# A change to a kernel

A Trainium2 kernel in Tile. Each change is traced through the code before it is run; then its result is given, and at the end why.

## The inputs

From the reference program:

~~~python
D_MODEL = 1024
BATCH = 1
SEQ = 256
DEPTH = 1
RET_HEADS = 8
RET_DK = 64
RET_DV = 128
RET_CHUNK = 128
DIFF_HEADS = 8
DIFF_DK = 64
DIFF_DV = 2 * DIFF_DK
Q_BLOCK = 128
EPS = 1e-6
RET_QK = RET_HEADS * RET_DK
RET_V = RET_HEADS * RET_DV
DIFF_QK = DIFF_HEADS * 2 * DIFF_DK
DIFF_V = DIFF_HEADS * DIFF_DV
IN_SPLITS = (RET_QK, RET_QK, RET_V, RET_V, DIFF_QK, DIFF_QK, DIFF_V, DIFF_V, D_MODEL, D_MODEL)
N_IN = 2 * RET_QK + 2 * RET_V + 2 * DIFF_QK + 2 * DIFF_V + 2 * D_MODEL
DEPTH_2 = 2
N_A = DEPTH_2 // 2
N_B = DEPTH_2 - N_A
N_HEADS = 16
HEAD_DIM = D_MODEL // N_HEADS
D_FF = 2816
CONV_WIDTH = 31
RMS_EPS = 1e-6
LN_EPS = 1e-5
HALF_STEP = 0.5
_drawn_inputs = setup_inputs
def setup_inputs(seed=0):
    out = dict(first_inputs(seed))
    for name, value in second_inputs(seed + 1).items():
        if name != "x":
            out[name + "_2"] = value
    return out
def setup_inputs(seed=0):
    import zlib
    import numpy as np
    out = dict(_drawn_inputs(seed))
    spreads = {}
    factors = {'ret_norm_g': 8.0,
     'diff_q_norm_g': 8.0,
     'diff_k_norm_g': 8.0,
     'diff_lq1': 200.0,
     'diff_lk1': 46.352,
     'diff_lq2': 8.0,
     'diff_lk2': 8.0,
     'diff_sub_norm_g': 8.0,
     'ffn1_norm_2': 5.305,
     'mix_norm_2': 4.666,
     'ffn2_norm_2': 6.256,
     'conv_b_pw1_2': 32.222,
     'conv_b_dw_2': 22.959,
     'conv_ln_g_2': 19.764,
     'conv_ln_b_2': 39.9,
     'conv_b_pw2_2': 28.198,
     'kv_norm_2': 18.5,
     'final_norm_2': 25.778}
    for name, (base, spread) in spreads.items():
        noise = np.random.default_rng([zlib.crc32(name.encode()), seed]).standard_normal(out[name].shape)
        drawn = base * np.exp(spread * noise) if base else spread * noise
        out[name] = __import__('jax').numpy.asarray(drawn.astype(out[name].dtype))
    for name, factor in factors.items():
        out[name] = (out[name] * factor).astype(out[name].dtype)
    return out
~~~

## The kernel

This version passes the check below. Parts that the changes do not touch are left out, as marked.

~~~python
from contextlib import ExitStack
import numpy as np
import concourse.bass as bass
import concourse.tile as tile
from concourse import mybir
F32 = mybir.dt.float32
F32R = mybir.dt.float32r
AF = mybir.ActivationFunctionType
ALU = mybir.AluOpType
AX = mybir.AxisListType
P = 128
S = 256
D = 1024
KD = D // P
DFF = 2816
KF = DFF // P
FSPLIT = (0, 8, 15, 22)
TAPS = 31
PAD = TAPS - 1
EPS = 1e-6
LN_EPS = 1e-5
# ... lines 22 to 27 stand in the diff
    ("b_pw1", 16), ("b_dw", 8), ("ln_g", 8), ("ln_b", 8), ("b_pw2", 8), ("w_dw", 8 * TAPS),
]
PCOL = {}
NPC = 0
# ... lines 32 to 86 stand in the diff
        self.q = list(gens)
    def add(self, g):
        self.q.append(g)
    def tick(self):
        for g in list(self.q):
            try:
                next(g)
            except StopIteration:
                self.q.remove(g)
    def drain(self):
        while self.q:
            self.tick()
def block_kernel(tc, A, out, taps=None):
    nc = tc.nc
    taps = taps or {}
    es = ExitStack()
    with es:
        body(es, tc, nc, A, out, taps)
# ... lines 105 to 113 stand in the diff
    psc = es.enter_context(tc.tile_pool(name="psc", bufs=2, space=PSUM))
    pat = es.enter_context(tc.tile_pool(name="pat", bufs=2, space=PSUM))
    psm = es.enter_context(tc.tile_pool(name="psm", bufs=1, space=PSUM))
    es.enter_context(tc.manual_schedule())
    def tap(name, t, shape):
        if name in taps:
            nc.sync.dma_start(out=taps[name], in_=t)
    w_in = A["w_in"]
    order = []
    for seg, n in (("qd", 8), ("kd", 8)):
        o = {"qd": 24, "kd": 32}[seg]
        order += [w_in[o + i] for i in range(n)]
    order += [A["w_vd"][i] for i in range(8)]
    order += [w_in[i] for i in range(0, 8)]
    order += [A["w_vr"][i] for i in range(8)]
    order += [w_in[48 + i] for i in range(8)]
    order += [w_in[16 + i] for i in range(8)]
    order += [w_in[56 + i] for i in range(8)]
    order += [w_in[64 + i] for i in range(8)]
    order += [A["w_do"][i] for i in range(8)]
    order += [A["w_ro"][i] for i in range(8)]
    order += [A["w_out"][i] for i in range(8)]
    def ffn_order(nm, l):
        o = []
        for f in range(KF):
            o += [A[nm + "g"][l, f], A[nm + "u"][l, f]]
        for n in range(KD):
            o += [A[nm + "d"][l, n][:, a:b, :] for a, b in zip(FSPLIT, FSPLIT[1:])]
        return o
    order += ffn_order("f1", 0)
    for c in range(KD):
        order += [A["w_p1"][c], A["w_p1"][8 + c]]
    order += [A["w_p2"][c] for c in range(KD)]
# ... lines 147 to 168 stand in the diff
    def cc(name):
        o, n = CCOL[name]
        return cst[:, o:o + n]
    ident = cc("ident")
    ones = const.tile([P, P], F32, name="ones")
    nc.vector.memset(ones, 1.0)
    epst = const.tile([P, 2], F32, name="epst")
    nc.vector.memset(epst[:, 0:1], EPS)
    nc.vector.memset(epst[:, 1:2], LN_EPS)
    zsel = const.tile([P, 64], F32, name="zsel")
# ... lines 179 to 181 left out
    zone = const.tile([P, 16], F32, name="zone")
    nc.gpsimd.memset(zone, 0.0)
    nc.gpsimd.memset(zone[:, 7:8], 1.0)
    ident_r = const.tile([P, P], F32R, name="ident_r")
    def mm(o, l, r, start, stop, **kw):
        nc.tensor.matmul(o, l, r, start=start, stop=stop, **kw)
    def mm3(o, wh, wl, xh, xl, start, stop, **kw):
        mm(o, wh, xh, start, False, **kw)
        mm(o, wh, xl, False, False, **kw)
        mm(o, wl, xh, False, stop, **kw)
    def split(dst_hi, dst_lo, src):
        nc.scalar.activation(dst_hi, src, AF.Copy)
        nc.vector.tensor_tensor(dst_lo, src, dst_hi.bitcast(F32), op=ALU.subtract)
# ... lines 195 to 204 stand in the diff
            self.x = [newx(t) for t, _, _ in targets]
# ... lines 206 to 219 stand in the diff
            elif k < KD - 1:
                sq = small.tile([P, S], F32, tag="nsq", name="nsq")
                nc.gpsimd.tensor_tensor(sq, h[k], h[k], op=ALU.mult)
                nc.gpsimd.tensor_tensor(self.acc, self.acc, sq, op=ALU.add)
# ... lines 224 to 231 stand in the diff
            nc.scalar.activation(self.R, ss[:, 0:S], AF.Sqrt, scale=1.0 / D, bias=epst[:, 0:1])
            nc.vector.reciprocal(self.R, self.R)
            self.R2 = self.R[:, None, :].to_broadcast([P, 2, S])
        def tokens(self):
            rt = pat.tile([P, 512], F32, tag="at", name="rt")
            for t in range(2):
                mm(rt[:, t:t + 1], self.R[:, t * P:(t + 1) * P], ident[:, 0:1], True, True)
# ... lines 239 to 272 stand in the diff
        return ps.rearrange("p (a b) -> p a b", a=2)
# ... lines 274 to 280 stand in the diff
                    ts = slice(t * P, (t + 1) * P)
                    mm3(ps[t], xh[k][:, ts], xl[k][:, ts], wh[:, j, :], wl[:, j, :],
                        k == 0, k == KD - 1)
            bg.tick()
        for t in range(2):
            nc.scalar.activation(dst[:, t, half_i * 512:(half_i + 1) * 512], ps[t], AF.Copy,
                                 scale=rtok[:, t:t + 1])
    def rsqrt_rows(ss, G, scale, pool):
        r = pool.tile([G, S], F32, tag="rr", name="rr")
        nc.scalar.activation(r, ss, AF.Sqrt, scale=scale, bias=epst[0:G, 0:1])
        nc.vector.reciprocal(r, r)
        rh = pool.tile([G, S], F32R, tag=f"rh{G}", name="rh")
        rl = pool.tile([G, S], F32R, tag=f"rl{G}", name="rl")
        split(rh, rl, r)
        return rh, rl
    b1 = ExitStack()
    s8 = b1.enter_context(tc.tile_pool(name="s8", bufs=8))
    at1 = b1.enter_context(tc.tile_pool(name="at1", bufs=1))
    at2 = b1.enter_context(tc.tile_pool(name="at2", bufs=2))
    def big(name, dt=F32):
        return s8.tile([P, KD, S], dt, tag="s8", name=name)
# ... lines 302 to 314 stand in the diff
        for hd in range(8):
            nc.scalar.activation(idh[:, hd, :], ident, AF.Copy, scale=2.0 ** -(hd + 1))
        sel32 = s8.tile([32, 32, 64], F32R, tag="s8", name="sel32")
        nc.scalar.activation(sel32, ident[0:32, 0:32][:, :, None].to_broadcast([32, 32, 64]), AF.Copy)
        lam = at1.tile([P, 4], F32, name="lam")
        prod = at1.tile([P, 2], F32, name="prod")
        nc.vector.tensor_tensor(prod[:, 0:1], pc("lq1"), pc("lk1"), op=ALU.mult)
        nc.vector.tensor_tensor(prod[:, 1:2], pc("lq2"), pc("lk2"), op=ALU.mult)
        lps = pat.tile([P, 512], F32, tag="at", name="lps")
        mm(lps[:, 0:2], ones, prod, True, True)
        nc.scalar.activation(lam[:, 0:2], lps[:, 0:2], AF.Exp)
        nc.vector.tensor_tensor(lam[:, 2:3], lam[:, 1:2], lam[:, 0:1], op=ALU.subtract)
        nc.vector.tensor_scalar(lam[:, 3:4], lam[:, 2:3], LAM_INIT, None, op0=ALU.subtract)
        qg = at1.tile([P, 1], F32, name="qg")
        nc.vector.tensor_scalar(qg, pc("q_g"), 0.125, None, op0=ALU.mult)
        subg = at1.tile([P, 8], F32, name="subg")
        sg0 = PCOL["sub_g"]
        nc.vector.tensor_scalar(subg, prm[:, sg0:sg0 + 8], 1.0 - LAM_INIT, None, op0=ALU.mult)
        return decay, dist_r, idh, sel32, lam, qg, subg
    qd, kd = big("qd"), big("kd")
    first = True
    for side, dst in enumerate((qd, kd)):
        for c in range(0, 8, 2):
# ... lines 338 to 343 stand in the diff
            else:
                lin2(ps, xh, xl)
            nc.vector.tensor_tensor(dst[:, c:c + 2, :], two(ps), n0.R2, op=ALU.mult)
            for j in range(2):
                sq = at2.tile([P, S], F32, tag="sq", name="sq")
                nc.gpsimd.tensor_tensor(sq, dst[:, c + j, :], dst[:, c + j, :], op=ALU.mult)
                def stat(sq=sq, g=side * 16 + 2 * (c + j)):
                    yield
                    yield
                    mm(ssd[0:32, 0:S], zsel[:, 31 - g:63 - g], sq, g == 0, g == 30)
                bg.add(stat())
        if side == 0:
            decay, dist_r, idh, sel32, lam, qg, subg = setup()
            n0.tokens()
    vd = big("vd").rearrange("p (t a) s -> p t (a s)", t=2)
    od = big("od")
    ctx = {}
# ... lines 361 to 366 left out
    def dhead(hd):
        rh, rl = ctx["rows"]
        bc = pat.tile([P, 512], F32, tag="at", name="bc")
        for side in range(2):
# ... lines 371 to 374 left out
        for side, (dst, g) in enumerate(((qd, qg[:, 0:1]), (kd, pc("k_g")))):
# ... lines 376 to 379 left out
        sc = [psc.tile([P, 512], F32, tag="sc", name="sc") for _ in range(2)]
        for j in range(2):
            pr = slice(64 * j, 64 * j + 64)
# ... lines 383 to 388 left out
        for j in range(2):
            for t in range(2):
                cs = slice(0, 256) if t == 0 else slice(256, 384)
# ... lines 392 to 398 left out
        at = at2.tile([P, 384], F32, tag="a", name="a")
        for t in range(2):
            cs = slice(0, 256) if t == 0 else slice(256, 384)
# ... lines 402 to 406 left out
        tp = pat.tile([P, 512], F32, tag="at", name="tp")
# ... lines 408 to 413 left out
        pv = pat.tile([P, 512], F32, tag="at", name="pv")
# ... lines 415 to 421 left out
        for hd in range(8):
# ... lines 423 to 439 left out
    for hf in range(2):
# ... lines 441 to 448 left out
    for hf in range(2):
        linv(xh, xl, hf, vr, n0.rtok, 4)
    bg.drain()
    orr = big("orr")
    def rhead(hd):
        pr = slice(64 * (hd % 2), 64 * (hd % 2) + 64)
        c = hd // 2
        sc = psc.tile([P, 512], F32, tag="sc", name="sc")
# ... lines 457 to 459 left out
        wt = at2.tile([P, 384], F32, tag="a", name="wt")
# ... lines 461 to 463 left out
        pv = pat.tile([P, 512], F32, tag="at", name="pv")
# ... lines 465 to 469 left out
    def head_stats(src, ss):
        for hd in range(8):
            sq = at2.tile([P, S], F32, tag="sq", name="sq")
# ... lines 473 to 477 left out
        for hd in range(8):
            bc = pat.tile([P, 512], F32, tag="at", name="bc")
# ... lines 480 to 495 left out
    ssd2 = psm.tile([P, 512], F32, tag="sm", name="ssd2")
# ... lines 497 to 501 left out
        for hd in range(8):
# ... lines 503 to 505 left out
    bg.drain()
# ... lines 507 to 513 left out
    bg.drain()
    ssr = psm.tile([P, 512], F32, tag="sm", name="ssr")
# ... lines 516 to 522 left out
    bg.drain()
    orh, orl = big("orh", F32R), big("orl", F32R)
    bg.add(gated(orr, gr, lambda hd: pc("ret_g", hd), ctx["rrows"], orh, orl))
    m = mgd
    odhs, odls = [odh[:, k, :] for k in range(8)], [odl[:, k, :] for k in range(8)]
    for c in range(0, 8, 2):
        ps = lint()
        lin2(ps, odhs, odls)
        nc.vector.tensor_tensor(m[:, c:c + 2, :], two(ps), mgd[:, c:c + 2, :], op=ALU.mult)
    bg.drain()
    orhs, orls = [orh[:, k, :] for k in range(8)], [orl[:, k, :] for k in range(8)]
    mh, ml = big("mh", F32R), big("ml", F32R)
    for c in range(0, 8, 2):
        ps = lint()
        lin2(ps, orhs, orls)
        t = at2.tile([P, 2, S], F32, tag="pt", name="gt")
        nc.vector.tensor_tensor(t, two(ps), mgr[:, c:c + 2, :], op=ALU.mult)
        nc.vector.tensor_tensor(t, t, m[:, c:c + 2, :], op=ALU.add)
# ... lines 541 to 661 stand in the diff
    ffn(n3, n4.chunk)
    for k in range(KD):
# ... lines 664 to 674 stand in the diff
    n5 = Norm([("x", "mixn", 8)])
    ffn(n4, n5.chunk)
    for k in range(KD):
        tap(f"l1f1_{k}", h[k], None)
# ... lines 679 to 783 stand in the diff
        o, n = CCOL[name]
        c[:, o:o + n] = a.reshape(P, n)
    p = np.arange(P)[:, None]
    put("ident", np.eye(P, dtype=np.float32))
    k = np.arange(S)[None, :]
    dist = P + p - k
    dist = np.where(dist >= 0, -dist.astype(np.float64), -(2.0 ** 110))
    put("dist", np.concatenate([dist, dist[:, P:]], 1))
# ... lines 792 to 798 stand in the diff
    for hd in range(8):
        rel = n - p
        dec[:, hd] = np.where(rel >= 0, np.exp(np.maximum(rel, 0) * lg[hd]), 0.0) * 0.125
    put("decay", dec)
    return c
def _lay(w):
    k, n = w.shape[-2:]
    lead = w.shape[:-2]
    w = w.reshape(*lead, k // P, P, n // P, P)
    return np.moveaxis(w, [-4, -3, -2, -1], [-2, -3, -4, -1])
def _lay_v(w):
    return w.reshape(4, 2, P, 2, 512).transpose(3, 0, 2, 1, 4).reshape(8, P, 2, 512)
def _lay_down(w):
    return w.reshape(2, KF, P, KD, P).transpose(0, 3, 2, 1, 4)
def _cols(v):
    return np.asarray(v).reshape(-1, P).T
def layout(inp):
    g = {k: np.asarray(v) for k, v in inp.items()}
    A = {}
# ... lines 818 to 835 left out
    prm = np.zeros((P, NPC), np.float32)
    def put(name, a):
        prm[:a.shape[0], PCOL[name]:PCOL[name] + a.shape[1]] = a
# ... lines 839 to 872 left out
~~~

## The check

Each version is built for the chip and then run in the instruction-level simulator with its race detector on. The run must end, and the outputs must be finite and agree with the reference within bounds. A version can fail by a data race, a semaphore race, a deadlock, NaN or inf, wrong values, a read of memory that it has not written, or a refusal by the build. The simulator fills memory that was never written with NaN and refuses most reads of bytes that still belong to an earlier tile. Tile gives a tile its slot at its first write; tiles of one tag take their slots in the order in which the code first writes them, while other ready work may be reordered; a deadlock over slots is found when the kernel is built.

## Change 1, to the kernel above

~~~diff
--- before.py
+++ after.py
@@ -22,6 +22,12 @@
 NEG = -1.0e30
 LAM_INIT = 0.2
 SLOT = KD * P
+CV_PE = (0, 0, 0, 0, 4, 25, 25, 25)
+CV_POOL = (13, 13, 13, 13, 13, 4, 4, 4)
+CV_EARLY = 60
+CV_RATE = 3
+AHEAD = (6, 4, 3)
+RINGS = (6, 5, 4)
 _PCOLS = [
     ("norm_g", 8), ("ret_g", 8), ("sub_g", 8), ("q_g", 1), ("k_g", 1), ("lq1", 1), ("lk1", 1),
     ("lq2", 1), ("lk2", 1), ("f1n", 16), ("mixn", 16), ("f2n", 16), ("kvn", 8), ("finn", 8),
@@ -32,55 +38,56 @@
 for _n, _w in _PCOLS:
     PCOL[_n] = NPC
     NPC += _w
-_CCOLS = [("ident", 128), ("dist", 384), ("tri", 128), ("smask", 384), ("decay", 8 * 256)]
+_CCOLS = [("ident", 128), ("dist", 384), ("tri", 128), ("smask", 256), ("decay", 8 * 256)]
 CCOL = {}
 NCC = 0
 for _n, _w in _CCOLS:
     CCOL[_n] = (NCC, _w)
     NCC += _w
 class Weights:
-    def __init__(self, nc, raw, hi, lo, order, ahead_dma, ahead_split):
+    def __init__(self, nc, raw, hi, lo, order, a_dma, a_hi, a_lo):
         self.nc, self.raw, self.hi, self.lo = nc, raw, hi, lo
         self.order = order
-        self.ad, self.asp = ahead_dma, ahead_split
-        self.raws, self.pairs = [], []
+        self.a_dma, self.a_hi, self.a_lo = a_dma, a_hi, a_lo
+        self.raws, self.his, self.los = [], [], []
         self.pos = 0
-    def _dma(self, i):
+    def _dma(self):
+        i = len(self.raws)
         ap = self.order[i]
         n = ap.shape[1] * ap.shape[2]
         t = self.raw.tile([P, SLOT], F32, tag="wraw", name=f"wraw{i}")
         self.nc.sync.dma_start(out=t[:, :n], in_=ap.rearrange("p a b -> p (a b)"))
-        self.raws.append(t)
-    def _split(self, i):
-        ap = self.order[i]
-        n = ap.shape[1] * ap.shape[2]
+        self.raws.append(t[:, :n])
+    def _hi(self):
+        i = len(self.his)
         r = self.raws[i]
-        h = self.hi.tile([P, SLOT], F32R, tag="whi", name=f"whi{i}")
-        l = self.lo.tile([P, SLOT], F32R, tag="wlo", name=f"wlo{i}")
-        self.nc.scalar.activation(h[:, :n], r[:, :n], AF.Copy)
-        self.nc.vector.tensor_tensor(l[:, :n], r[:, :n], h.bitcast(F32)[:, :n], op=ALU.subtract)
-        self.raws[i] = None
-        sh = dict(a=ap.shape[1])
-        self.pairs.append((
-            h[:, :n].rearrange("p (a b) -> p a b", **sh), l[:, :n].rearrange("p (a b) -> p a b", **sh)
-        ))
-    def fill(self):
+        h = self.hi.tile([P, SLOT], F32R, tag="whi", name=f"whi{i}")[:, :r.shape[1]]
+        self.nc.scalar.activation(h, r, AF.Copy)
+        self.his.append(h)
+    def _lo(self):
+        i = len(self.los)
+        r, h = self.raws[i], self.his[i]
+        l = self.lo.tile([P, SLOT], F32R, tag="wlo", name=f"wlo{i}")[:, :r.shape[1]]
+        self.nc.vector.tensor_tensor(l, r, h.bitcast(F32), op=ALU.subtract)
+        self.los.append(l)
+    def fill(self, n_dma, n_hi, n_lo):
         last = len(self.order)
-        while len(self.pairs) < min(self.pos + self.asp, last):
-            while len(self.raws) < min(len(self.pairs) + self.ad, last):
-                self._dma(len(self.raws))
-            self._split(len(self.pairs))
-        while len(self.raws) < min(len(self.pairs) + self.ad, last):
-            self._dma(len(self.raws))
-    def fill1(self):
-        while len(self.raws) < 3:
-            self._dma(len(self.raws))
-        self._split(0)
+        while True:
+            if len(self.raws) < min(n_dma, last) and len(self.raws) - len(self.los) < self.a_dma:
+                self._dma()
+            elif len(self.los) < min(n_lo, last) and len(self.los) < len(self.his):
+                self._lo()
+            elif len(self.his) < min(n_hi, last) and len(self.his) < len(self.raws):
+                self._hi()
+            else:
+                return
     def next(self):
-        self.fill()
-        w = self.pairs[self.pos]
-        self.pairs[self.pos] = None
+        i = self.pos
         self.pos += 1
+        self.fill(i + self.a_dma + self.a_lo, i + self.a_hi, i + self.a_lo)
+        sh = dict(a=self.order[i].shape[1])
+        w = [t[i].rearrange("p (a b) -> p a b", **sh) for t in (self.his, self.los)]
+        self.raws[i] = self.his[i] = self.los[i] = None
         return w
 class Rows:
     def __init__(self, gens=()):
@@ -105,9 +112,9 @@
 def body(es, tc, nc, A, out, taps):
     PSUM = bass.MemoryType.PSUM
     const = es.enter_context(tc.tile_pool(name="const", bufs=1))
-    rawp = es.enter_context(tc.tile_pool(name="rawp", bufs=5))
-    hip = es.enter_context(tc.tile_pool(name="hip", bufs=5))
-    lop = es.enter_context(tc.tile_pool(name="lop", bufs=5))
+    rawp = es.enter_context(tc.tile_pool(name="rawp", bufs=RINGS[0]))
+    hip = es.enter_context(tc.tile_pool(name="hip", bufs=RINGS[1]))
+    lop = es.enter_context(tc.tile_pool(name="lop", bufs=RINGS[2]))
     xp = es.enter_context(tc.tile_pool(name="xp", bufs=1))
     small = es.enter_context(tc.tile_pool(name="small", bufs=2))
     plin = es.enter_context(tc.tile_pool(name="plin", bufs=3, space=PSUM))
@@ -147,22 +154,20 @@
     order += ffn_order("f2", 0)
     order += [A["w_k"][c] for c in range(KD)]
     order += ffn_order("f1", 1)
-    order += [A["w_q"][c] for c in range(4)]
-    order += [A["w_v"][c] for c in range(4)]
-    order += [A["w_q"][c] for c in range(4, 8)]
-    order += [A["w_v"][c] for c in range(4, 8)]
+    order += [A["w_q"][c] for c in range(KD)]
+    order += [A["w_v"][c] for c in range(KD)]
     order += [A["w_ao"][c] for c in range(KD)]
     order += ffn_order("f2", 1)
-    W = Weights(nc, rawp, hip, lop, order, 5, 4)
+    W = Weights(nc, rawp, hip, lop, order, *AHEAD)
     h_all = xp.tile([P, KD, S], F32, name="h_all")
     h = [h_all[:, k, :] for k in range(KD)]
     prm = const.tile([P, NPC], F32, name="prm")
     nc.scalar.dma_start(out=prm, in_=A["params"])
     nc.sync.dma_start(out=h_all[:, 0:2, :], in_=A["x"][:, 0:2, :])
-    W._dma(0)
+    W._dma()
     nc.sync.dma_start(out=h_all[:, 2:8, :], in_=A["x"][:, 2:8, :])
-    cst = const.tile([P, 1024], F32, name="cst")
-    nc.gpsimd.dma_start(out=cst, in_=A["consts"][:, 0:1024])
+    cst = const.tile([P, 896], F32, name="cst")
+    nc.gpsimd.dma_start(out=cst, in_=A["consts"][:, 0:896])
     def pc(name, j=0):
         c = PCOL[name] + j
         return prm[:, c:c + 1]
@@ -195,10 +200,17 @@
     xpool = {"x": xp}
     def newx(tag):
         xp = xpool[tag]
-        return (
-            [xp.tile([P, S], F32R, tag=f"{tag}h{k}", name=f"{tag}h{k}") for k in range(KD)],
-            [xp.tile([P, S], F32R, tag=f"{tag}l{k}", name=f"{tag}l{k}") for k in range(KD)],
-        )
+        th = xp.tile([P, KD, S], F32R, tag=f"{tag}h", name=f"{tag}h")
+        tl = xp.tile([P, KD, S], F32R, tag=f"{tag}l", name=f"{tag}l")
+        return [th[:, k, :] for k in range(KD)], [tl[:, k, :] for k in range(KD)], th, tl
+    ev = Rows()
+    def post(g):
+        next(g)
+        ev.add(g)
+    def wnext():
+        w = W.next()
+        ev.tick()
+        return w
     class Norm:
         def __init__(self, targets, stats=True):
             self.targets = targets
@@ -206,14 +218,17 @@
             self.stats = stats
             self.acc = None
         def chunk(self, k):
-            for (tag, gn, gj), (xh, xl) in zip(self.targets, self.x):
-                g = pc(gn, gj + k)
-                nc.scalar.activation(xh[k], h[k], AF.Copy, scale=g)
+            post(self._chunk(k))
+        def _chunk(self, k):
+            for (tag, gn, gj), (xh, xl, _, _) in zip(self.targets, self.x):
+                nc.scalar.activation(xh[k], h[k], AF.Copy, scale=pc(gn, gj + k))
+            self._sums(k)
+            yield
+            for (tag, gn, gj), (xh, xl, _, _) in zip(self.targets, self.x):
                 nc.vector.scalar_tensor_tensor(
-                    out=xl[k], in0=h[k], scalar=g, in1=xh[k].bitcast(F32),
+                    out=xl[k], in0=h[k], scalar=pc(gn, gj + k), in1=xh[k].bitcast(F32),
                     op0=ALU.mult, op1=ALU.subtract)
-            if not self.stats:
-                return
+        def _sums(self, k):
             if k == 0:
                 self.acc = small.tile([P, S], F32, tag="nacc", name="nacc")
                 nc.gpsimd.tensor_tensor(self.acc, h[k], h[k], op=ALU.mult)
@@ -224,8 +239,9 @@
             else:
                 self.sq = small.tile([P, S], F32, tag="nsq7", name="nsq7")
                 nc.scalar.activation(self.sq, h[k], AF.Square)
+        def sums(self):
+            nc.vector.tensor_tensor(self.acc, self.acc, self.sq, op=ALU.add)
         def finish(self):
-            nc.vector.tensor_tensor(self.acc, self.acc, self.sq, op=ALU.add)
             ss = psm.tile([P, 512], F32, tag="sm", name="ss")
             mm(ss[:, 0:S], ones, self.acc, True, True)
             self.R = small.tile([P, S], F32, tag="R", name="R")
@@ -239,34 +255,38 @@
             self.rtok = const.tile([P, 2], F32, tag="rtok", name="rtok")
             nc.vector.tensor_copy(self.rtok, rt[:, 0:2])
     bg = Rows()
-    def lin1(ps, xh, xl, kn=KD):
-        wh, wl = W.next()
-        for k in range(kn):
-            mm3(ps, wh[:, k, :], wl[:, k, :], xh[k], xl[k], k == 0, k == kn - 1)
-        bg.tick()
-    def lin2(ps, xh, xl, late=False, mid=None):
+    def lin2(ps, xh, xl, late=False, hook=None):
         if late:
-            ws = [W.next(), W.next()]
-            for c in range(2):
-                wh, wl = ws[c]
-                for k in range(KD - 1):
+            ws = [wnext(), wnext()]
+            for k in range(KD):
+                for c in range(2):
+                    wh, wl = ws[c]
                     mm3(ps[:, c * S:(c + 1) * S], wh[:, k, :], wl[:, k, :], xh[k], xl[k],
-                        c == 0 and k == 0, False)
-            if mid is not None:
-                mid()
-            k = KD - 1
-            for c in range(2):
-                wh, wl = ws[c]
-                mm3(ps[:, c * S:(c + 1) * S], wh[:, k, :], wl[:, k, :], xh[k], xl[k], False, c == 1)
+                        c == 0 and k == 0, c == 1 and k == KD - 1)
             bg.tick()
             bg.tick()
         else:
             for c in range(2):
-                wh, wl = W.next()
+                wh, wl = wnext()
                 for k in range(KD):
                     mm3(ps[:, c * S:(c + 1) * S], wh[:, k, :], wl[:, k, :], xh[k], xl[k],
                         c == 0 and k == 0, c == 1 and k == KD - 1)
+                if c == 0 and hook is not None:
+                    hook()
                 bg.tick()
+    def pairs(xh, xl, n, evac, norm=None):
+        held = []
+        for i in range(n):
+            ps = lint()
+            def hook():
+                norm.finish()
+                post(evac(0, held.pop()))
+            lin2(ps, xh, xl, late=(i == 0), hook=hook if held else None)
+            if i == 0 and norm is not None:
+                held.append(ps)
+                norm.sums()
+            else:
+                post(evac(i, ps))
     def lint():
         return plin.tile([P, 512], F32, tag="lin", name="lin")
     def two(ps):
@@ -274,7 +294,7 @@
     def linv(xh, xl, half_i, dst, rtok, tiles):
         ps = [lint(), lint()]
         for kq in range(tiles):
-            wh, wl = W.next()
+            wh, wl = wnext()
             for j in range(2):
                 k = kq * 2 + j
                 for t in range(2):
@@ -302,13 +322,14 @@
     n0 = Norm([("x", "norm_g", 0)])
     for k in range(KD):
         n0.chunk(k)
+        ev.drain()
         if k == 1:
-            W.fill1()
-    xh, xl = n0.x[0]
+            W.fill(3, 1, 1)
+    xh, xl, _, _ = n0.x[0]
     def setup():
         nc.scalar.activation(ident_r, ident, AF.Copy)
         decay = at1.tile([P, 8, 256], F32, name="decay")
-        nc.gpsimd.dma_start(out=decay, in_=A["consts"][:, 1024:].rearrange("p (a b) -> p a b", a=8))
+        nc.gpsimd.dma_start(out=decay, in_=A["consts"][:, 896:].rearrange("p (a b) -> p a b", a=8))
         dist_r = at1.tile([P, 384], F32R, name="dist_r")
         nc.scalar.activation(dist_r, cc("dist"), AF.Copy)
         idh = at1.tile([P, 8, P], F32R, name="idh")
@@ -338,6 +359,7 @@
             ps = lint()
             if first:
                 lin2(ps, xh, xl)
+                n0.sums()
                 n0.finish()
                 ssd = psm.tile([P, 512], F32, tag="sm", name="ssd")
                 first = False
@@ -541,121 +563,211 @@
         split(mh[:, c:c + 2, :], ml[:, c:c + 2, :], t)
     mhs, mls = [mh[:, k, :] for k in range(8)], [ml[:, k, :] for k in range(8)]
     n1 = Norm([("x", "f1n", 0)])
-    for c in range(0, 8, 2):
-        ps = lint()
-        lin2(ps, mhs, mls, late=(c == 0))
+    def mevac(i, ps):
+        hh = h_all[:, 2 * i:2 * i + 2, :]
+        nc.vector.tensor_tensor(hh, two(ps), hh, op=ALU.add)
         for j in range(2):
-            nc.vector.tensor_tensor(h[c + j], ps[:, j * S:(j + 1) * S], h[c + j], op=ALU.add)
-            n1.chunk(c + j)
+            n1.chunk(2 * i + j)
+        yield
+    pairs(mhs, mls, 4, mevac)
     for k in range(KD):
         tap(f"b1_{k}", h[k], None)
     b1.close()
     def ffn(norm, nxt):
-        xh, xl = norm.x[0]
+        xh, xl, _, _ = norm.x[0]
         with tc.tile_pool(name="mid", bufs=1) as midp, tc.tile_pool(name="ftmp", bufs=3) as ft:
             mh, ml = [], []
-            for f in range(KF):
-                ps = lint()
-                lin2(ps, xh, xl, late=(f == 0), mid=norm.finish if f == 0 and norm.stats else None)
+            def evac(f, ps):
                 t = ft.tile([P, 2, S], F32, tag="t", name="t")
                 nc.vector.tensor_tensor(t, two(ps), norm.R2, op=ALU.mult)
                 sg = ft.tile([P, S], F32, tag="sg", name="sg")
                 nc.scalar.activation(sg, t[:, 0, :], AF.Silu)
+                yield
                 mf = ft.tile([P, S], F32, tag="mf", name="mf")
                 nc.vector.tensor_tensor(mf, sg, t[:, 1, :], op=ALU.mult)
                 a = midp.tile([P, S], F32R, name=f"mh{f}")
                 b = midp.tile([P, S], F32R, name=f"ml{f}")
-                split(a, b, mf)
                 mh.append(a)
                 ml.append(b)
+                nc.scalar.activation(a, mf, AF.Copy)
+                yield
+                nc.vector.tensor_tensor(b, mf, a.bitcast(F32), op=ALU.subtract)
+            pairs(xh, xl, KF, evac, norm if norm.stats else None)
             for n in range(KD):
                 ps = lint()
                 for f0, f1 in zip(FSPLIT, FSPLIT[1:]):
-                    wh, wl = W.next()
+                    wh, wl = wnext()
                     for f in range(f0, f1):
                         k = f - f0
                         mm3(ps[:, 0:S], wh[:, k, :], wl[:, k, :], mh[f], ml[f], f == 0, f == KF - 1)
                 nc.vector.scalar_tensor_tensor(out=h[n], in0=ps[:, 0:S], scalar=0.5, in1=h[n],
                                                op0=ALU.mult, op1=ALU.add)
                 nxt(n)
+    NPE = CV_PE
+    NPOOL = CV_POOL
+    w0 = PCOL["w_dw"]
+    def tap_w(c, j):
+        o = w0 + c * TAPS + j
+        return prm[:, o:o + 1]
+    units = [(c, j) for c in range(KD) for j in range(NPOOL[c], NPOOL[c] + NPE[c])]
+    diag = {}
+    def build_diag(pool, us):
+        dg = pool.tile([P, len(us), P], F32, name="dg")
+        for i, (c, j) in enumerate(us):
+            nc.scalar.activation(dg[:, i, :], ident, AF.Copy, scale=tap_w(c, j))
+            diag[c, j] = dg[:, i, :]
+            if i % 2:
+                yield
     def conv(norm, nxt):
-        xh, xl = norm.x[0]
+        xh, xl, _, _ = norm.x[0]
         with tc.tile_pool(name="cv", bufs=1) as cv, tc.tile_pool(name="ct", bufs=3) as ct:
             glu = [cv.tile([P, PAD + S], F32, name=f"glu{c}") for c in range(KD)]
-            y = [cv.tile([P, S], F32, name=f"y{c}") for c in range(KD)]
+            y_all = cv.tile([P, KD, S], F32, name="y_all")
+            y = [y_all[:, c, :] for c in range(KD)]
+            yp = [cv.tile([P, S], F32, name=f"yp{c}") for c in range(KD)]
             for c in range(KD):
                 nc.gpsimd.memset(glu[c][:, 0:PAD], 0.0)
-            w0 = PCOL["w_dw"]
-            def tap_w(c, j):
-                o = w0 + c * TAPS + j
-                return prm[:, o:o + 1]
-            mean = psc.tile([P, 512], F32, tag="sc", name="mean")
             om = cv.tile([P, P], F32, name="om")
             nc.vector.memset(om, 1.0 / D)
-            def conv_chunk(c):
-                nc.vector.tensor_scalar(y[c], glu[c][:, 0:S], tap_w(c, 0), pc("b_dw", c),
-                                        op0=ALU.mult, op1=ALU.add)
-                for j in range(1, TAPS):
-                    nc.vector.scalar_tensor_tensor(out=y[c], in0=glu[c][:, j:j + S], scalar=tap_w(c, j), in1=y[c],
+            banks = [psc.tile([P, 512], F32, tag="sc", name="yd") for _ in range(2)]
+            banks += [pat.tile([P, 512], F32, tag="at", name="yd") for _ in range(2)]
+            yd = [banks[c % 4][:, (c // 4) * S:(c // 4) * S + S] for c in range(KD)]
+            def win(c, j):
+                return glu[c][:, j:j + S]
+            def pool_lane():
+                for c in range(0, KD, 2):
+                    while c + 1 >= ctx["glu"]:
+                        yield
+                    for j in range(max(NPOOL[c], NPOOL[c + 1])):
+                        for d in (c, c + 1):
+                            if j >= NPOOL[d]:
+                                continue
+                            if j == 0:
+                                nc.scalar.activation(yp[d], win(d, j), AF.Identity, scale=tap_w(d, j),
+                                                     bias=pc("b_dw", d))
+                            else:
+                                pr = ct.tile([P, S], F32, tag="pr", bufs=4, name="pr")
+                                nc.scalar.activation(pr, win(d, j), AF.Copy, scale=tap_w(d, j))
+                                nc.gpsimd.tensor_tensor(yp[d], yp[d], pr, op=ALU.add)
+                                yield
+                    ctx["pool_done"] = c + 2
+            def dve_unit(c, j, first):
+                if first:
+                    nc.vector.tensor_scalar(yd[c], win(c, j), tap_w(c, j), None, op0=ALU.mult)
+                else:
+                    nc.vector.scalar_tensor_tensor(out=yd[c], in0=win(c, j), scalar=tap_w(c, j), in1=yd[c],
                                                    op0=ALU.mult, op1=ALU.add)
-                    if j % 4 == 3:
+            def merge(d):
+                nc.vector.tensor_tensor(y[d], yd[d], yp[d], op=ALU.add)
+                if NPE[d]:
+                    nc.vector.tensor_tensor(y[d], y[d], ctx["ype"][d], op=ALU.add)
+                ctx["ready"].append(d)
+            def dve_lane():
+                for c in range(0, KD, 2):
+                    while c + 1 >= ctx["glu"]:
                         yield
-                mm(mean[:, 0:S], om, y[c], c == 0, c == KD - 1)
-            def conv_all():
+                    js = [range(NPOOL[d] + NPE[d], TAPS) for d in (c, c + 1)]
+                    for i in range(max(len(js[0]), len(js[1]))):
+                        for d, r in zip((c, c + 1), js):
+                            if i < len(r):
+                                dve_unit(d, r[i], i == 0)
+                                yield
+                    if c == 4:
+                        merge(0)
+                        merge(1)
+                        yield
+            def pe_lane():
                 for c in range(KD):
-                    while c >= ctx["glu"]:
+                    if not NPE[c]:
+                        continue
+                    if c % 2 == 0 or not NPE[c - 1]:
+                        bank = lint()
+                    ps = bank[:, (c % 2) * S:(c % 2) * S + S]
+                    for i in range(NPE[c]):
+                        j = NPOOL[c] + i
+                        mm(ps, diag[c, j], win(c, j), i == 0, i == NPE[c] - 1)
                         yield
-                    yield from conv_chunk(c)
-            ctx["glu"] = 0
-            bg.add(conv_all())
-            for c in range(KD):
-                ps = lint()
-                lin2(ps, xh, xl, late=(c == 0), mid=norm.finish if c == 0 else None)
+                    ctx["ype"][c] = ps
+            ctx.update(glu=0, pool_done=0, ype={}, ready=[])
+            def lane(g, n):
+                while True:
+                    for _ in range(n):
+                        try:
+                            next(g)
+                        except StopIteration:
+                            return
+                    yield
+            bg.add(lane(pool_lane(), 3))
+            bg.add(lane(dve_lane(), CV_RATE))
+            if len(units) > CV_EARLY:
+                bg.add(build_diag(cv, units[:len(units) - CV_EARLY]))
+            def evac(c, ps):
                 t = ct.tile([P, 2, S], F32, tag="t", name="t")
                 nc.vector.tensor_tensor(t, two(ps), norm.R2, op=ALU.mult)
                 sg = ct.tile([P, S], F32, tag="sg", name="sg")
                 nc.scalar.activation(sg, t[:, 1, :], AF.Sigmoid, bias=pc("b_pw1", 8 + c))
+                yield
                 nc.vector.scalar_tensor_tensor(out=glu[c][:, PAD:], in0=t[:, 0, :], scalar=pc("b_pw1", c), in1=sg,
                                                op0=ALU.add, op1=ALU.mult)
                 ctx["glu"] = c + 1
+            pairs(xh, xl, KD, evac, norm)
+            ev.drain()
+            mean = psm.tile([P, 512], F32, tag="sm", name="mean")
+            bg.add(lane(pe_lane(), 6))
             bg.drain()
-            mn = ct.tile([P, S], F32, tag="mn", name="mn")
+            nc.scalar.preload_act_table(AF.Sqrt)
+            for c in range(2, KD):
+                merge(c)
+            for i, c in enumerate(ctx["ready"]):
+                mm(mean[:, 0:S], om, y[c], i == 0, i == KD - 1)
+            mn = ct.tile([P, S], F32, tag="mn", bufs=1, name="mn")
             nc.scalar.activation(mn, mean[:, 0:S], AF.Copy)
-            var = psc.tile([P, 512], F32, tag="sc", name="var")
-            for c in range(KD):
-                nc.vector.tensor_tensor(y[c], y[c], mn, op=ALU.subtract)
-                sq = ct.tile([P, S], F32, tag="sq", name="sq")
-                nc.scalar.activation(sq, y[c], AF.Square)
-                for t in range(2):
-                    mm(var[:, t:t + 1], sq[:, t * P:(t + 1) * P], ones[:, 0:1],
-                       c == 0 and t == 0, c == KD - 1 and t == 1)
-            r = ct.tile([P, 4], F32, tag="lr", name="lr")
-            nc.scalar.activation(r[:, 0:2], var[:, 0:2], AF.Sqrt, scale=1.0 / D, bias=epst[:, 1:2])
-            nc.vector.reciprocal(r[:, 2:4], r[:, 0:2])
-            rb = psm.tile([P, 512], F32, tag="sm", name="rb")
-            for t in range(2):
-                mm(rb[:, t * P:(t + 1) * P], r[:, 2 + t:3 + t].to_broadcast([P, P]), ident, True, True)
-            zh, zl = newx("x")
-            for c in range(KD):
-                nc.vector.tensor_tensor(y[c], y[c], rb[:, 0:S], op=ALU.mult)
-                z = ct.tile([P, S], F32, tag="z", name="z")
-                nc.scalar.activation(z, y[c], AF.Silu, scale=pc("ln_g", c), bias=pc("ln_b", c))
-                split(zh[c], zl[c], z)
+            mn2 = mn[:, None, :].to_broadcast([P, 2, S])
+            var = psm.tile([P, 512], F32, tag="sm", name="var")
             for c in range(0, KD, 2):
-                ps = lint()
-                lin2(ps, zh, zl, late=(c == 0))
+                yy = y_all[:, c:c + 2, :]
+                nc.vector.tensor_tensor(yy, yy, mn2, op=ALU.subtract)
+                sq = ct.tile([P, 2, S], F32, tag="t", name="sq")
+                nc.scalar.activation(sq, yy, AF.Square)
                 for j in range(2):
-                    n = c + j
+                    mm(var[:, 0:S], om, sq[:, j, :], c + j == 0, c + j == KD - 1)
+            r = ct.tile([P, S], F32, tag="lr", bufs=1, name="lr")
+            nc.scalar.activation(r, var[:, 0:S], AF.Sqrt, bias=epst[:, 1:2])
+            nc.scalar.preload_act_table(AF.Silu)
+            nc.vector.reciprocal(r, r)
+            r2 = r[:, None, :].to_broadcast([P, 2, S])
+            zh, zl, zh_all, zl_all = newx("x")
+            zs = []
+            for c in range(0, KD + 2, 2):
+                if c < KD:
+                    yy = y_all[:, c:c + 2, :]
+                    nc.vector.tensor_tensor(yy, yy, r2, op=ALU.mult)
+                    z = ct.tile([P, 2, S], F32, tag="t", name="z")
+                    zs.append(z)
+                    for j in range(2):
+                        nc.scalar.activation(z[:, j, :], y[c + j], AF.Silu, scale=pc("ln_g", c + j),
+                                             bias=pc("ln_b", c + j))
+                if c > 0:
+                    split(zh_all[:, c - 2:c, :], zl_all[:, c - 2:c, :], zs[c // 2 - 1])
+            def evac2(i, ps):
+                for j in range(2):
+                    n = 2 * i + j
                     nc.vector.scalar_tensor_tensor(out=h[n], in0=ps[:, j * S:(j + 1) * S], scalar=pc("b_pw2", n),
                                                    in1=h[n], op0=ALU.add, op1=ALU.add)
                     nxt(n)
+                yield
+            pairs(zh, zl, 4, evac2)
     xpool["y"] = es.enter_context(tc.tile_pool(name="yp", bufs=1))
     n2 = Norm([("x", "mixn", 0)])
+    dgs = ExitStack()
+    bg.add(build_diag(dgs.enter_context(tc.tile_pool(name="dgp", bufs=1)), units[len(units) - CV_EARLY:]))
     ffn(n1, n2.chunk)
+    bg.drain()
     for k in range(KD):
         tap(f"f1_{k}", h[k], None)
     n3 = Norm([("y", "f2n", 0)])
     conv(n2, n3.chunk)
+    dgs.close()
     for k in range(KD):
         tap(f"cv_{k}", h[k], None)
     n4 = Norm([("x", "f1n", 8), ("y", "kvn", 0)])
@@ -664,11 +776,11 @@
         tap(f"f2_{k}", h[k], None)
     kvp = es.enter_context(tc.tile_pool(name="kvp", bufs=1))
     kt = kvp.tile([P, KD, S], F32, name="kt")
-    kvh, kvl = n4.x[1]
-    for c in range(0, KD, 2):
-        ps = lint()
-        lin2(ps, kvh, kvl, late=(c == 0), mid=n4.finish if c == 0 else None)
-        nc.vector.tensor_tensor(kt[:, c:c + 2, :], two(ps), n4.R2, op=ALU.mult)
+    kvh, kvl, _, _ = n4.x[1]
+    def kevac(i, ps):
+        nc.vector.tensor_tensor(kt[:, 2 * i:2 * i + 2, :], two(ps), n4.R2, op=ALU.mult)
+        yield
+    pairs(kvh, kvl, 4, kevac, n4)
     n4.tokens()
     kv_rtok = n4.rtok
     n4.stats = False
@@ -679,105 +791,123 @@
     with tc.tile_pool(name="sa", bufs=1) as sa, tc.tile_pool(name="sb", bufs=2) as sb:
         qt = sa.tile([P, KD, S], F32, name="qt")
         vt = sa.tile([P, 2, D], F32, name="vt")
-        ntri = sa.tile([P, P], F32, name="ntri")
-        nc.vector.tensor_scalar(ntri, cc("tri"), -1.0, None, op0=ALU.mult)
-        nones = sa.tile([P, P], F32, name="nones")
-        nc.vector.memset(nones, -1.0)
-        smask = sa.tile([P, 384], F32R, name="smask")
-        nc.scalar.activation(smask, cc("smask"), AF.Copy)
+        ntri = sa.tile([P, P], F32R, name="ntri")
+        nc.scalar.activation(ntri, cc("tri"), AF.Copy, scale=-1.0)
+        nones = sa.tile([P, P], F32R, name="nones")
+        nc.scalar.activation(nones, ones, AF.Copy, scale=-1.0)
+        smask = sa.tile([P, 2, S], F32R, name="smask")
+        nc.scalar.activation(smask, cc("smask")[:, None, 0:S].to_broadcast([P, 2, S]), AF.Copy)
         xpool["o"] = sa
-        oh, ol = newx("o")
+        oh, ol, _, _ = newx("o")
         wts = {}
-        def shead(hd):
-            pr = slice(64 * (hd % 2), 64 * (hd % 2) + 64)
-            c = hd // 2
-            z = psc.tile([P, 512], F32, tag="sc", name="z")
-            mm(z[:, 0:384], ident_r, smask, True, False)
-            mm(z[:, 0:256], kt[pr, c, 0:P], qt[pr, c, :], False, False)
-            mm(z[:, 256:384], kt[pr, c, P:S], qt[pr, c, P:S], False, True)
-            yield
-            e = sb.tile([P, 384], F32, tag="e", name="e")
-            nc.scalar.activation(e, z[:, 0:384], AF.Abs)
+        def spair(c):
+            zx = psc.tile([P, 512], F32, tag="sc", name="zx")
+            zy = pat.tile([P, 512], F32, tag="at", name="zy")
+            mm(zx, ident_r, smask.rearrange("p a b -> p (a b)"), True, False)
+            mm(zy[:, 0:S], ident_r, smask[:, :, 0:P], True, False)
+            for j in range(2):
+                pr = slice(64 * j, 64 * j + 64)
+                mm(zx[:, j * S:(j + 1) * S], kt[pr, c, 0:P], qt[pr, c, :], False, j == 1)
+                mm(zy[:, j * P:(j + 1) * P], kt[pr, c, P:S], qt[pr, c, P:S], False, j == 1)
+            e = sb.tile([P, 768], F32, tag="e", name="e")
+            nc.scalar.activation(e[:, 0:512], zx, AF.Abs)
+            nc.scalar.activation(e[:, 512:768], zy[:, 0:S], AF.Abs)
             nc.scalar.activation(e, e, AF.Exp, scale=-1.0)
             nc.scalar.activation(e, e, AF.Ln, bias=1.0)
-            sp = sb.tile([P, 384], F32, tag="sp", name="sp")
-            nc.vector.scalar_tensor_tensor(out=sp, in0=z[:, 0:384], scalar=0.0, in1=e, op0=ALU.max, op1=ALU.add)
+            yield
+            sp = sb.tile([P, 768], F32, tag="sp", name="sp")
+            nc.vector.scalar_tensor_tensor(out=sp[:, 0:512], in0=zx, scalar=0.0, in1=e[:, 0:512],
+                                           op0=ALU.max, op1=ALU.add)
+            nc.vector.scalar_tensor_tensor(out=sp[:, 512:768], in0=zy[:, 0:S], scalar=0.0, in1=e[:, 512:768],
+                                           op0=ALU.max, op1=ALU.add)
+            sh = sb.tile([P, 768], F32R, tag="sh", name="sh")
+            sl = sb.tile([P, 768], F32R, tag="sl", name="sl")
+            split(sh, sl, sp)
             yield
             kw = dict(skip_group_check=True)
-            mm(z[:, 0:256], ntri, sp[:, 0:256], False, False, **kw)
-            mm(z[:, 128:256], nones, sp[:, 256:384], False, False, **kw)
-            mm(z[:, 256:384], ntri, sp[:, 256:384], False, True, **kw)
-            yield
-            wt = sa.tile([P, 384], F32, tag="wt", bufs=10, name="wt")
-            nc.scalar.activation(wt, z[:, 0:384], AF.Exp)
-            wts[hd] = wt
-        pvs = {}
+            far = zx.rearrange("p (a b) -> p a b", a=2)[:, :, P:S]
+            for m in (sh, sl):
+                m1 = m[:, 512:768].rearrange("p (a b) -> p a b", a=2)
+                mm(zx, ntri, m[:, 0:512], False, False, **kw)
+                mm(far, nones, m1, False, m is sl, **kw)
+                mm(zy[:, 0:S], ntri, m[:, 512:768], False, m is sl, **kw)
+            wt = sa.tile([P, 768], F32, tag="wt", bufs=8, name="wt")
+            nc.scalar.activation(wt[:, 0:512], zx, AF.Exp)
+            nc.scalar.activation(wt[:, 512:768], zy[:, 0:S], AF.Exp)
+            wts[c] = wt
         def spv(c):
-            pv = pat.tile([P, 512], F32, tag="at", name="pv")
+            pv = psm.tile([P, 512], F32, tag="sm", name="pv")
+            wt = wts.pop(c)
             for j in range(2):
                 hd = 2 * c + j
                 ds_ = slice(hd * 64, hd * 64 + 64)
                 pr = slice(64 * j, 64 * j + 64)
-                wt = wts.pop(hd)
-                mm(pv[pr, 0:256], vt[:, 0, ds_], wt[:, 0:256], True, False)
-                mm(pv[pr, 128:256], vt[:, 1, ds_], wt[:, 256:384], False, True)
+                mm(pv[pr, 0:256], vt[:, 0, ds_], wt[:, j * S:(j + 1) * S], True, False)
+                mm(pv[pr, 128:256], vt[:, 1, ds_], wt[:, 512 + j * P:512 + (j + 1) * P], False, True)
             of = sb.tile([P, S], F32, tag="of", name="of")
             nc.vector.tensor_copy(of, pv[:, 0:256])
             split(oh[c], ol[c], of)
-        def heads(cs):
-            for c in cs:
-                while c >= ctx["q"]:
-                    yield
-                a, b = shead(2 * c), shead(2 * c + 1)
-                for _ in range(4):
-                    for g in (a, b):
-                        try:
-                            next(g)
-                        except StopIteration:
-                            pass
-                    yield
-        def pvgen(cs, hf):
-            for c in cs:
-                while ctx["v"] <= hf or 2 * c + 1 not in wts:
+        def heads():
+            run = []
+            c = 0
+            while c < KD or run:
+                for g in list(run):
+                    try:
+                        next(g)
+                    except StopIteration:
+                        run.remove(g)
+                if c < KD and len(run) < 2 and c < ctx["q"]:
+                    g = spair(c)
+                    next(g)
+                    run.append(g)
+                    c += 1
+                yield
+        def pvgen():
+            for c in range(KD):
+                while ctx["v"] <= c // 4 or c not in wts:
                     yield
                 yield
                 spv(c)
-                yield
         ctx["q"], ctx["v"] = 0, 0
-        bg.add(heads(range(8)))
-        bg.add(pvgen(range(4), 0))
-        xh5, xl5 = n5.x[0]
+        bg.add(heads())
+        bg.add(pvgen())
+        xh5, xl5, _, _ = n5.x[0]
+        def qevac(i, ps):
+            c = 2 * i
+            nc.vector.scalar_tensor_tensor(out=qt[:, c:c + 2, :], in0=two(ps), scalar=0.125, in1=n5.R2,
+                                           op0=ALU.mult, op1=ALU.mult)
+            if c == 0:
+                nc.scalar.preload_act_table_set("natural_log_exp_and_others")
+            ctx["q"] = c + 2
+            yield
+        pairs(xh5, xl5, 4, qevac, n5)
         for hf in range(2):
-            for c in range(4 * hf, 4 * hf + 4, 2):
-                ps = lint()
-                lin2(ps, xh5, xl5, late=(c == 0), mid=n5.finish if c == 0 else None)
-                nc.vector.scalar_tensor_tensor(out=qt[:, c:c + 2, :], in0=two(ps), scalar=0.125, in1=n5.R2,
-                                               op0=ALU.mult, op1=ALU.mult)
-                ctx["q"] = c + 2
             linv(kvh, kvl, hf, vt, kv_rtok, 4)
             ctx["v"] = hf + 1
-            if hf == 1:
-                bg.add(pvgen(range(4, 8), 1))
         bg.drain()
         n6 = Norm([("x", "f2n", 8)])
-        for c in range(0, KD, 2):
-            ps = lint()
-            lin2(ps, oh, ol, late=(c == 0))
+        def oevac(i, ps):
+            hh = h_all[:, 2 * i:2 * i + 2, :]
+            nc.vector.tensor_tensor(hh, two(ps), hh, op=ALU.add)
             for j in range(2):
-                n = c + j
-                nc.vector.tensor_tensor(h[n], ps[:, j * S:(j + 1) * S], h[n], op=ALU.add)
-                n6.chunk(n)
+                n6.chunk(2 * i + j)
+            yield
+        pairs(oh, ol, 4, oevac)
     for k in range(KD):
         tap(f"sa_{k}", h[k], None)
     n7 = Norm([])
-    ffn(n6, n7.chunk)
-    n7.finish()
-    with tc.tile_pool(name="fin", bufs=2) as fin:
-        for k in range(KD):
-            o = fin.tile([P, S], F32, tag="o", bufs=4, name="o")
-            nc.vector.scalar_tensor_tensor(out=o, in0=h[k], scalar=pc("finn", k), in1=n7.R,
-                                           op0=ALU.mult, op1=ALU.mult)
-            (nc.sync if k % 2 else nc.scalar).dma_start(out=out[:, k, :], in_=o)
+    with tc.tile_pool(name="fin", bufs=1) as fin:
+        hg = fin.tile([P, KD, S], F32, name="hg")
+        def last(n):
+            nc.scalar.activation(hg[:, n, :], h[n], AF.Copy, scale=pc("finn", n))
+            n7.chunk(n)
+        ffn(n6, last)
+        nc.scalar.preload_act_table(AF.Sqrt)
+        n7.sums()
+        n7.finish()
+        for k in range(0, KD, 2):
+            nc.vector.tensor_tensor(hg[:, k:k + 2, :], hg[:, k:k + 2, :], n7.R2, op=ALU.mult)
+            (nc.sync if k % 4 else nc.scalar).dma_start(out=out[:, k:k + 2, :], in_=hg[:, k:k + 2, :])
 def _const_table():
     c = np.zeros((P, NCC), np.float32)
     def put(name, a):
@@ -792,7 +922,7 @@
     q = np.arange(P)[None, :]
     put("tri", (p >= q).astype(np.float32))
     sm = np.where(p < q, 0.0, NEG)
-    put("smask", np.concatenate([sm, np.zeros((P, P)), sm], 1))
+    put("smask", np.concatenate([sm, np.zeros((P, P))], 1))
     lg = np.log1p(-np.exp2(-5.0 - np.arange(8, dtype=np.float64)))
     n = np.arange(S)[None, :]
     dec = np.zeros((P, 8, 256))
~~~

### Trace

1. Hunks in order.
- Constants `CV_*`, `AHEAD = (6, 4, 3)`, `RINGS = (6, 5, 4)`; `smask` 384→256 columns, `cst` 896, `decay` from column 896.
- `Weights`: separate `_dma/_hi/_lo`, tags `wraw/whi/wlo`.
- Order: all `w_q`, then all `w_v`.
- `newx`: one tile per tag; `ev`, `post`, `wnext`; `Norm._chunk` defers the `xl` write; `sums` split out.
- `lin2` late form interleaves two column halves; `pairs` holds `ps` 0.
- `ffn.evac` in three stages.
- `conv`: taps split over Pool, DVE (`yd` in `psc`/`pat` banks) and PE (`plin`, `diag`); `mean`, `var` in `psm`; pool `dgp`.
- Attention: `spair` with `zx` (`psc`), `zy` (`pat`); `pv` in `psm`; `wt` 8 slots.
- Final `hg`, paired output DMAs.

2. Constants. 128+384+128+256 = 896, so `cst` ends exactly where `decay` starts, matching both DMAs.

3. Weight rings: is a slot claimed before its last reader is issued? `next` at i calls `fill(i+9, i+4, i+3)`. Highest `whi` index i+3 takes the slot of i−2; highest `wlo` index i+2 takes the slot of i−2. In the late form the second `wnext` (i+1) takes slots of i−1, whose matmuls are already written. Raw is capped by `len(raws) - len(los) < 6` against 6 slots. At i=0: raw 6 reuses slot 0, whose `_lo` came from `W.fill(3, 1, 1)`. Entries set to `None` are index i only, already split. No cycle arises.

4. Deferred writes. `xl[7]` is pending after the last `chunk`; the late `lin2` ticks `ev` twice in `[wnext(), wnext()]` before any `mm3`. `self.sq` is written on the first `next`, before `sums`. In `ffn` with `norm.stats` true, `evac(0)` is posted in the hook of i=1 and appends `mh[0]` at the next `wnext`, ahead of `evac(1)`. `evac(21)` writes `a` at the first down `wnext` and `b` at the second; f=21 is read after the third (`FSPLIT` 15..22). There `norm.R2` is set by `finish` just before `evac(0)`. Every read has its writer first.

5. Late `lin2`. `start` is true only for c=0, k=0; it clears the bits of the bank, so c=1, k=0 overwrites columns 256..511 and later k add. The Trainium skill, "PSUM — Partial Sum Buffer", gives this as a working idiom for disjoint columns.

6. Conv taps. c=0: Pool 0..12, DVE 13..30. c=4: Pool 0..12, PE 13..16, DVE 17..30. c=7: Pool 0..3, PE 4..28, DVE 29..30. All 31 are covered. `units` has 4+75 = 79 entries; 60 are built during `ffn(n1)` (30 yields, 44 ticks), 19 in `conv` (9 yields, 16 ticks), all before `pe_lane`. `merge(0)` comes after 36+36+16 DVE yields; Pool finished pair 0 after 24 yields at the same rate of 3. In `pe_lane`, c=5 starts in the bank of c=4 after that group ended, so only bits clear and the data stays. Two of three `plin` slots are held until `merge`. Each DVE instruction has at most one PSUM input; in the taps GpSimd touches `yp`, `pr` in SBUF only. `var` uses `om` = 1/D, so the dropped `scale` is accounted for. `mean` is copied to `mn` before `var` takes the one `psm` slot.

7. SBUF in bytes per partition, attention phase: rings 61440, `xp` 24576, `small` 8192, `yp` 16384, `kvp` 8192; `sa` 8192+8192+512+512+2048+16384+24576 = 60416; `sb` 2×(4×3072+1024) = 26624. Sum 205824. `const`: `prm` 390×4 → 1568, `cst` 3584, `ones` 512, `epst` 32, `zsel` 256, `zone` 64, `ident_r` 512, `rtok` 32 = 6560. Total 212384 against about 208 KiB (about 212,800), about 400 spare. Lines 179 to 181 are left out and are not counted. The first `ffn` with `dgp` is about 200.6 KiB, conv about 195 KiB. On the printed lines it fits, narrowly.

8. `spair` slots and masks. Tick t starts pair 0, t+1 starts pair 1, t+2 finishes pair 0 and then starts pair 2: two live, matching `psc`, `pat`, `sb` at 2 slots. `zx` gets [sm, 0, sm, 0], `zy` gets [sm, sm]; `far` is columns 128..255 of each head. This equals the old per-head layout. `pvgen` waits for `ctx["v"]` and `wts`; eight `wt` slots hold all pairs.

9. `spair` score matmuls: do two row tiles write one bank? The loop issues, with `pr = slice(64 * j, 64 * j + 64)`:
- j=0: `mm(zx[:, 0:256], kt[0:64, c, 0:P], ...)`, then `mm(zy[:, 0:128], kt[0:64, ...])`: rows 0..63.
- j=1: `mm(zx[:, 256:512], kt[64:128, ...])`, then `mm(zy[:, 128:256], ...)`: rows 64..127.
The Trainium skill, "TensorE: Matmul & The Clock Gate", says the row tile follows the operands' start partition, and that matmuls of distinct row groups run concurrently; they start and end in program order, which does not forbid overlap. Both row tiles write all 128 partitions, so all four quadrants of bank `zx`, and likewise of `zy`. The PSUM page cited above warns that different row tiles may not access one bank at once, that software must synchronize them, and that disjoint columns give no protection. Tile gives two TensorE instructions queue order only. Between the two `zx` writes stands only the `zy` j=0 matmul; no instruction of another engine reads the bank in between, so no semaphore wait falls there. The interleave may space the writes in time, but it is not a wait. The removed `shead` gave each head its own `z` tile, so that separation went with it.

10. Remaining places. `spv` writes `pv[pr, ...]`, column tiles on different quadrants with full-row operands, which may share a bank. The final block scales `hg` by `n7.R2` after `sums` and `finish`, and each DMA names disjoint columns of `out`. The bodies of `preload_act_table` and `preload_act_table_set` are not printed; the Trainium skill does not say how the builder treats them.

11. Weighing. Rings, deferred writes, conv indices and accumulation bits close. Space passes with about 400 bytes to spare on the printed lines, so a refusal remains possible but is not shown. The one open fault is step 9: in the first `spair(0)`, row tiles 0 and 64 write banks `zx` and `zy` with no wait between them, on every schedule. The forecast is a PSUM bank conflict reported as a data race, with a pass as the main alternative if the intervening matmul counts as ordering.

Verdict before the run: it fails with a data race (chance of passing: 36 in 100).

### Result

The version failed with a data race.

~~~text
PsumBankConflict: PSUM bank conflict (core 0): PE WRITE(zx_12482) and the earlier PE WRITE(zx_12482) both use PSUM bank 3, partitions 0-31, and nothing orders them: the earlier instruction is PE instruction #8029 and engine PE is only synchronized with PE instructions through #8026. PSUM collision: two Tensor Engine matmuls from different row tiles (stationary operands at SBUF partitions 0 and 64, tiling mode 64x128) write the same PSUM bank quadrant (partitions 0-127 and 0-127) without ordering. The PE array runs different row tiles of one tiling mode concurrently; on trn2 this is NRT error 1004 (PSUM_COLLISION) at 4 or more fp32 columns per matmul and silently wrong sums at 1-2 columns.
Prior Instruction I-12486 :  PE Matmult wait:S[DVE_49]>=983 out=[dt.float32@zx_12482_set:[[512, 128], [1, 256]]] in=[dt.float32@qt_12371_set:[[2048, 64], [1, 256]], dt.float32@kt_9806_set:[[2048, 64], [1, 128]]] start_tensor_calc=False stop_tensor_calc=False tile_size=(64, 128) tile_position=(0, 0) 
Current Instruction I-12488 :  PE Matmult out=[dt.float32@zx_12482_set+256:[[512, 128], [1, 256]]] in=[dt.float32@qt_12371_set+131072:[[2048, 64], [1, 256]], dt.float32@kt_9806_set+131072:[[2048, 64], [1, 128]]] start_tensor_calc=False stop_tensor_calc=True tile_size=(64, 128) tile_position=(64, 0)  update:S[PE_49]+=5
~~~

## Trying a fix

Step 9 found it. Instructions I-12486 and I-12488 are the `zx` score writes for j=0 and j=1, positions (0, 0) and (64, 0), in bank 3; the check names partitions 0-31. PE is synchronized only through #8026, before #8029. `zy` repeats the slip; the fix gives each head its own bank.

~~~diff
--- before.py
+++ after.py
@@ -804,20 +804,19 @@
             zx = psc.tile([P, 512], F32, tag="sc", name="zx")
             zy = pat.tile([P, 512], F32, tag="at", name="zy")
-            mm(zx, ident_r, smask.rearrange("p a b -> p (a b)"), True, False)
-            mm(zy[:, 0:S], ident_r, smask[:, :, 0:P], True, False)
-            for j in range(2):
+            for j, z in enumerate((zx, zy)):
                 pr = slice(64 * j, 64 * j + 64)
-                mm(zx[:, j * S:(j + 1) * S], kt[pr, c, 0:P], qt[pr, c, :], False, j == 1)
-                mm(zy[:, j * P:(j + 1) * P], kt[pr, c, P:S], qt[pr, c, P:S], False, j == 1)
+                mm(z[:, 0:384], ident_r, smask.rearrange("p a b -> p (a b)")[:, 0:384], True, False)
+                mm(z[:, 0:256], kt[pr, c, 0:P], qt[pr, c, :], False, False)
+                mm(z[:, 256:384], kt[pr, c, P:S], qt[pr, c, P:S], False, True)
             e = sb.tile([P, 768], F32, tag="e", name="e")
-            nc.scalar.activation(e[:, 0:512], zx, AF.Abs)
-            nc.scalar.activation(e[:, 512:768], zy[:, 0:S], AF.Abs)
+            nc.scalar.activation(e[:, 0:384], zx[:, 0:384], AF.Abs)
+            nc.scalar.activation(e[:, 384:768], zy[:, 0:384], AF.Abs)
             nc.scalar.activation(e, e, AF.Exp, scale=-1.0)
             nc.scalar.activation(e, e, AF.Ln, bias=1.0)
             yield
             sp = sb.tile([P, 768], F32, tag="sp", name="sp")
-            nc.vector.scalar_tensor_tensor(out=sp[:, 0:512], in0=zx, scalar=0.0, in1=e[:, 0:512],
+            nc.vector.scalar_tensor_tensor(out=sp[:, 0:384], in0=zx[:, 0:384], scalar=0.0, in1=e[:, 0:384],
                                            op0=ALU.max, op1=ALU.add)
-            nc.vector.scalar_tensor_tensor(out=sp[:, 512:768], in0=zy[:, 0:S], scalar=0.0, in1=e[:, 512:768],
+            nc.vector.scalar_tensor_tensor(out=sp[:, 384:768], in0=zy[:, 0:384], scalar=0.0, in1=e[:, 384:768],
                                            op0=ALU.max, op1=ALU.add)
             sh = sb.tile([P, 768], F32R, tag="sh", name="sh")
@@ -826,13 +825,12 @@
             yield
             kw = dict(skip_group_check=True)
-            far = zx.rearrange("p (a b) -> p a b", a=2)[:, :, P:S]
             for m in (sh, sl):
-                m1 = m[:, 512:768].rearrange("p (a b) -> p a b", a=2)
-                mm(zx, ntri, m[:, 0:512], False, False, **kw)
-                mm(far, nones, m1, False, m is sl, **kw)
-                mm(zy[:, 0:S], ntri, m[:, 512:768], False, m is sl, **kw)
+                for o, z in ((0, zx), (384, zy)):
+                    mm(z[:, 0:256], ntri, m[:, o:o + 256], False, False, **kw)
+                    mm(z[:, 128:256], nones, m[:, o + 256:o + 384], False, False, **kw)
+                    mm(z[:, 256:384], ntri, m[:, o + 256:o + 384], False, m is sl, **kw)
             wt = sa.tile([P, 768], F32, tag="wt", bufs=8, name="wt")
-            nc.scalar.activation(wt[:, 0:512], zx, AF.Exp)
-            nc.scalar.activation(wt[:, 512:768], zy[:, 0:S], AF.Exp)
+            nc.scalar.activation(wt[:, 0:384], zx[:, 0:384], AF.Exp)
+            nc.scalar.activation(wt[:, 384:768], zy[:, 0:384], AF.Exp)
             wts[c] = wt
         def spv(c):
@@ -843,6 +841,6 @@
                 ds_ = slice(hd * 64, hd * 64 + 64)
                 pr = slice(64 * j, 64 * j + 64)
-                mm(pv[pr, 0:256], vt[:, 0, ds_], wt[:, j * S:(j + 1) * S], True, False)
-                mm(pv[pr, 128:256], vt[:, 1, ds_], wt[:, 512 + j * P:512 + (j + 1) * P], False, True)
+                mm(pv[pr, 0:256], vt[:, 0, ds_], wt[:, j * 384:j * 384 + 256], True, False)
+                mm(pv[pr, 128:256], vt[:, 1, ds_], wt[:, j * 384 + 256:(j + 1) * 384], False, True)
             of = sb.tile([P, S], F32, tag="of", name="of")
             nc.vector.tensor_copy(of, pv[:, 0:256])
~~~

Among the score matmuls, row tile 0 now writes only `zx` and row tile 64 only `zy`, so the scores of the two heads of a pair never share a bank. The first 384 columns of flat `smask` are [sm, 0, sm], the mask of the old `shead`. Tile counts and byte totals stay unchanged. The new risk is a wrong column offset; 256 + 128 per head closes at 768. A later fault in the output projection or final block could still appear, but a pass is likelier. Chance of passing: 84 in 100.

The patched version passed the check.

The pass confirms that the new columns agree across scores, masks, corrections and `spv`; the patched version was not run on a chip. It cures the fault in both banks, with no order added between the heads. The pairs, the split of `sp` into `sh` and `sl`, and the tile sizes stay. Given up are the correction matmuls shared by two heads: twelve narrower ones replace six. No other printed place needs mending.

## Why change 1 failed

The rule comes from the Trainium skill, "PSUM — Partial Sum Buffer": different row tiles may not write one bank at once, and software must synchronize them. Before the change each `shead` fixed one `pr` and owned its `z` tile. A chip can meet the fault too, when the two writes overlap in time: that page records error 1004 at 4 or more fp32 columns, and these matmuls write 256 and 128.

The trace in hindsight. Step 9 decided it, with the right cause. Two sizes in step 7 are a little high: "about 200.6 KiB" for the first `ffn` recounts to 205216 bytes, 200.4 KiB, and "about 195 KiB" for conv to 199072 bytes, 194.4 KiB. The attention total of 212384 recounts as written, with about 400 spare, though it does not count lines 179 to 181, which are left out. The result settles three doubts: the build accepted the space, it accepted the `preload_act_table` and `preload_act_table_set` calls, whose bodies step 10 could not trace, and the intervening `zy` matmul does not count as ordering. The second conflict named in step 9, on `zy`, was not reported, and the patched version does not have it.

To carry over. When a change puts several matmuls into one PSUM bank, check the start partition of each matmul's operands: slices at partitions 0 and 64 are different row tiles, and in one tiling mode with overlapping output quadrants they need separate banks, a wait or an explicit drain, even when their columns are disjoint.
